# A change to a kernel

A Trainium2 kernel in raw Bass for eight cores. Each change is traced through the code before it is run; then its result is given, and at the end why.

## The inputs

From the reference program:

~~~python
D_MODEL = 1024
BATCH = 16
SEQ = 2048
DEPTH = 1
DEC_BATCH = 16
DEC_SEQ = 32
PAST_LEN = 2048
CHUNK = 64
D_RNN = 1024
N_RNN_HEADS = 16
RNN_HEAD_DIM = D_RNN // N_RNN_HEADS
CONV_W = 4
LRU_C = 8.0
D_GMLP = 1024
N_GMLP_GROUPS = 8
GMLP_GROUP_DIM = D_GMLP // N_GMLP_GROUPS
MLP_CHUNK = 128
D_FF = ((8 * D_MODEL // 3 + 255) // 256) * 256
D_IN = 2 * D_RNN + 2 * D_GMLP + 2 * D_MODEL
EPS = 1e-6
kernel_name = "hawk_gmlp_parallel_streaming_encoder"
def setup_inputs(seed: int = 0) -> dict:
    key = jax.random.key(seed)
    ks = jax.random.split(key, 32)
    f32 = jnp.float32
    def nrm(k, shape, scale):
        return jax.random.normal(k, shape, f32) * scale
    def gain(k, shape):
        return 1.0 + 0.05 * jax.random.normal(k, shape, f32)
    a0 = jax.random.uniform(ks[11], (DEPTH, D_RNN), f32, 0.9, 0.999)
    sp = -jnp.log(a0) / LRU_C
    lam = -jnp.log(jnp.expm1(sp))
    return {
        "x_prompt": nrm(ks[0], (BATCH, SEQ, D_MODEL), 1.0),
        "x_sample": nrm(ks[1], (DEC_BATCH, DEC_SEQ, D_MODEL), 1.0),
        "state_rglru_h": nrm(ks[2], (DEPTH, DEC_BATCH, D_RNN), 0.5),
        "state_rglru_conv": nrm(ks[3], (DEPTH, DEC_BATCH, CONV_W - 1, D_RNN), 1.0),
        "g_pre_mix": gain(ks[4], (DEPTH, D_MODEL)),
        "w_in": nrm(ks[5], (DEPTH, D_MODEL, D_IN), D_MODEL ** -0.5),
        "conv_w": nrm(ks[6], (DEPTH, CONV_W, D_RNN), CONV_W ** -0.5),
        "conv_b": nrm(ks[7], (DEPTH, D_RNN), 0.01),
        "w_a": nrm(ks[8], (DEPTH, N_RNN_HEADS, RNN_HEAD_DIM, RNN_HEAD_DIM), RNN_HEAD_DIM ** -0.5),
        "b_a": nrm(ks[9], (DEPTH, N_RNN_HEADS, RNN_HEAD_DIM), 0.01),
        "w_x": nrm(ks[10], (DEPTH, N_RNN_HEADS, RNN_HEAD_DIM, RNN_HEAD_DIM), RNN_HEAD_DIM ** -0.5),
        "b_x": nrm(ks[12], (DEPTH, N_RNN_HEADS, RNN_HEAD_DIM), 0.01),
        "lam": lam,
        "w_br_a": nrm(ks[13], (DEPTH, D_RNN, D_MODEL), D_RNN ** -0.5),
        "ln_g": gain(ks[14], (DEPTH, D_GMLP)),
        "ln_b": nrm(ks[15], (DEPTH, D_GMLP), 0.01),
        "w_s": nrm(ks[16], (DEPTH, N_GMLP_GROUPS, MLP_CHUNK, MLP_CHUNK), MLP_CHUNK ** -0.5),
        "b_s": gain(ks[17], (DEPTH, N_GMLP_GROUPS, MLP_CHUNK)),
        "w_br_b": nrm(ks[18], (DEPTH, D_GMLP, D_MODEL), D_GMLP ** -0.5),
        "w_out": nrm(ks[19], (DEPTH, D_MODEL, D_MODEL), D_MODEL ** -0.5),
        "g_post_mix": gain(ks[20], (DEPTH, D_MODEL)),
        "g_pre_ffn": gain(ks[21], (DEPTH, D_MODEL)),
        "w_ffn_in": nrm(ks[22], (DEPTH, D_MODEL, 2 * D_FF), D_MODEL ** -0.5),
        "w_ffn_out": nrm(ks[23], (DEPTH, D_FF, D_MODEL), D_FF ** -0.5),
        "g_post_ffn": gain(ks[24], (DEPTH, D_MODEL)),
    }
~~~

## The kernel

This version passes the check below. Parts that the changes do not touch are left out, as marked.

~~~python
import contextlib
from collections import deque
import numpy as np
import concourse.bass as bass
import concourse.mybir as mybir
from concourse.bass_utils import run_bass_kernel_spmd
F32 = mybir.dt.float32
BF16 = mybir.dt.bfloat16
AF = mybir.ActivationFunctionType
ALU = mybir.AluOpType
NCORES = 8
D = 1024
NCH = 8
DFF = 2816
NFF = 22
# ... lines 16 to 22 left out
V_GPM, V_GPF, V_CB, V_BA, V_BX, V_LAM, V_CW, V_LNG = 0, 1, 2, 3, 4, 5, 6, 10
NVEC = 11
R_GPM, R_GPF, R_LNG, R_LNB, R_BS = 0, 1, 2, 3, 4
NROW = 5
def piece_table():
# ... lines 28 to 40 left out
    add("ma", [("w_in", 0, 8, 4 * D + 256 * h, 256) for h in range(4)])
    add("ba", [("w_br_a", 0, 8, 256 * h, 256) for h in range(4)])
    add("out", [("w_out", 4 * kh, 4, 512 * n, 512) for n in range(2) for kh in range(2)])
    add("fg", [("w_ffn_in", 0, 8, 256 * q, 256) for q in range(NFF // 2)])
    add("fu", [("w_ffn_in", 0, 8, DFF + 256 * q, 256) for q in range(NFF // 2)])
    add("fo", [("w_ffn_out", 4 * r, 4 if r < 5 else 2, 512 * n, 512) for n in range(2) for r in range(6)])
    return tab, ids
PIECES, PID = piece_table()
# ... lines 49 to 72 left out
class Prog:
# ... lines 74 to 88 left out
    def op(self, eng, fn, reads=(), writes=(), dma_sem=None, serial=False, cost=100.0, table=None, kb=0.0):
# ... lines 90 to 130 left out
        if dma_sem is not None:
            self.free[eng] = start + (570.0 if eng == "pool" else 60.0)
            self.dma_order.append(o)
            busy = self.dma_free > start
# ... lines 135 to 138 left out
            else:
                at = max(self.act_dma if eng == "act" else self.sp_dma, start)
                at += kb * self.DMA_NS * (2 if (busy if eng == "act" else self.pool_dma > at) else 1)
# ... lines 142 to 209 left out
class Stage:
    __slots__ = ("key", "fn", "needs", "after", "pe", "nb", "acq", "idle")
    def __init__(self, key, fn, needs, after, pe, nb, acq, idle):
# ... lines 213 to 215 left out
        self.needs = needs
        self.after = after
        self.pe = pe
        self.nb = nb
        self.acq = acq
class Tile:
    def __init__(self, b, t0, nchunk, samp, last):
# ... lines 223 to 229 left out
        self.subs = [(s, 128, s * 128) for s in range(nchunk)]
        if samp:
            self.subs.append((nchunk, 64, self.np_))
        self.nchunk = nchunk
def make_tiles():
    plan = [[4, 4, 4, 4], [4, 3, 3, 3, 3]]
    tiles = []
    for b, cs in enumerate(plan):
        t = 0
        for i, n in enumerate(cs):
            end = i == len(cs) - 1
# ... lines 241 to 245 left out
def build_program():
# ... lines 247 to 256 left out
    vecs_in = din("vecs", [128, NVEC, NCH])
# ... lines 258 to 266 left out
    cs_o = dout("cs", [128, NCH, 2, 3])
# ... lines 268 to 272 left out
    with contextlib.ExitStack() as es:
# ... lines 274 to 280 left out
        xnT2 = sb("xnT", [128, 2, NCH, TMAX], BF16)
# ... lines 282 to 300 left out
        ffT = sb("ffT", [128, NFF, TMAX], BF16)
# ... lines 302 to 304 left out
        xsb = [ffT[:, 12 + 2 * i:14 + 2 * i, :].rearrange("p j t -> p (j t)") for i in range(4)]
# ... lines 306 to 311 left out
        def c_xsb(i):
            return [("ffT", 12 + 2 * i), ("ffT", 13 + 2 * i)]
# ... lines 314 to 322 left out
        vecs = sb("vecs_sb", [128, NVEC, NCH])
# ... lines 324 to 334 left out
        ps = es.enter_context(nc.psum_tensor("ps", [128, 8, 512], F32))
        psb = ps[:].bitcast(BF16)
# ... lines 337 to 347 left out
        def record(P, plan):
# ... lines 349 to 354 left out
            def act(fn, n, reads, writes, ptr=0, table=None):
                P.op("act", fn, reads, writes, cost=170.0 + 0.833 * n + 80.0 * ptr, table=table)
# ... lines 357 to 366 left out
            busy = set()
            def bank():
                at = P.free["pe"]
                b = min((b for b in range(8) if b not in busy),
                        key=lambda b: (max(at, P.idle_from(("ps", b))), (b ^ 1) not in busy, P.idle_from(("ps", b ^ 1)), b))
                busy.add(b)
                return b
            def pair():
                b = min((b for b in range(0, 8, 2) if b not in busy and b + 1 not in busy),
                        key=lambda b: max(P.idle_from(("ps", b)), P.idle_from(("ps", b + 1))))
                busy.update((b, b + 1))
                return b
            def banks_at(n):
                if n == "pair":
                    ts = [max(P.idle_from(("ps", b)), P.idle_from(("ps", b + 1))) for b in range(0, 8, 2)
                          if b not in busy and b + 1 not in busy]
                    return min(ts) if ts else None
                ts = sorted(P.idle_from(("ps", b)) for b in range(8) if b not in busy)
# ... lines 385 to 402 left out
            def load(pid):
# ... lines 404 to 406 left out
                if pid in cached:
                    dma("sp", lambda e: e.dma_start(out=wring[:, slot, 0:n], in_=wsc[pid, :, 0:n]), ring_sems[slot], n / 4,
                        [("wsc", pid)], [("wr", slot)])
                    return
                dma("pool", lambda e: e.dma_start(out=wring[:, slot, 0:n], in_=wall[pid, :, 0:n]), cast_sems[slot], n / 2,
                    (), [("wr", slot)])
# ... lines 413 to 416 left out
            def fill():
# ... lines 418 to 421 left out
                while wo and P.ready([("wr", wo[0])]) <= at and ("xl", 1, 3) in done:
                    copy_back(wo.popleft())
                while free and W["next"] < most and P.idle_from(("wr", free[0])) <= at:
                    load(stream[W["next"]])
                    W["next"] += 1
            def copy_back(slot):
                pid, n = todo_wo.pop(slot)
                dma("sp", lambda e: e.dma_start(out=wsc[pid, :, 0:n], in_=wring[:, slot, 0:n]), wo_sems[slot], n / 4,
                    [("wr", slot)], [("wsc", pid)])
# ... lines 431 to 461 left out
            def su_vin():
                cdma(lambda e: e.dma_start(out=vecs[:], in_=vecs_in), writes=[("vecs",)])
            def su_decay():
                dve(lambda e: e.tensor_scalar(out=vecs[:, V_BA:V_BX + 1, :], in0=vecs[:, V_BA:V_BX + 1, :],
                                              scalar1=0.5, scalar2=None, op0=ALU.mult), 16, [("vecs",)], [("vecs",)])
                lam = vecs[:, V_LAM, :]
                act(lambda e: e.activation(out=cneg[:], in_=lam, func=AF.Abs), 8, [("vecs",)], [("cneg",)])
                act(lambda e: e.activation(out=cneg[:], in_=cneg[:], func=AF.Exp, scale=-1.0), 8, [("cneg",)], [("cneg",)], table="exp")
                act(lambda e: e.activation(out=cneg[:], in_=cneg[:], func=AF.Ln, bias=1.0), 8, [("cneg",)], [("cneg",)], table="ln")
                dve(lambda e: e.tensor_scalar(out=hcn[:], in0=lam, scalar1=-1.0, scalar2=0.0, op0=ALU.mult, op1=ALU.max),
                    8, [("vecs",)], [("hcn",)])
# ... lines 473 to 476 left out
            def su_gates_in():
                for dst, cn, src, c0, jj in gate_in:
                    cdma(lambda e, src=src, c0=c0: e.dma_start(out=ffF[:, c0:c0 + 512].rearrange("p (c j) -> p c j", c=NCH), in_=src),
                         reads=[("wr", 6)], writes=[("ffT", j) for j in jj], kb=256, eng="sp")
# ... lines 481 to 497 left out
            def su_spat_in():
                cdma(lambda e: e.dma_start(out=wst, in_=wst_in), reads=[("wr", 7)], writes=c_wst, kb=512, eng="sp")
# ... lines 500 to 510 left out
            def su_wsum():
                for h in range(3):
# ... lines 513 to 521 left out
                    busy.discard(b)
            def su_add():
                for g0, n in ((0, 3), (3, 3), (6, 2)):
# ... lines 525 to 528 left out
                    pv = ps[:, b, 0:160 * n].rearrange("p (g q) -> p g q", g=n)
                    dve(lambda e, g0=g0, n=n, pv=pv: e.tensor_copy(out=add2[:, g0:g0 + n, :], in_=pv[:, :, 0:128]), 128 * n,
                        [("ps", b)], [("add2",)])
                    dve(lambda e, g0=g0, n=n, pv=pv: e.tensor_copy(out=add2s[:, g0:g0 + n, :], in_=pv[:, :, 128:160]), 32 * n,
                        [("ps", b)], [("add2s",)])
                    busy.discard(b)
# ... lines 535 to 538 left out
                    cdma(lambda e, gb=gb, row=row: e.dma_start(out=gb[:], in_=rows_in[row].partition_broadcast(128)), writes=[(cn,)], eng="sp", kb=512)
            def rstd(ss, PT, eps, ss2=None):
                r = stat()
                if ss2 is None:
                    pool(lambda e: e.tensor_scalar(out=stats[0:PT, r:r + 1], in0=stats[0:PT, ss:ss + 1],
                                                   scalar1=eps, scalar2=None, op0=ALU.add), 1, [("st", ss)], [("st", r)])
                else:
                    pool(lambda e: e.tensor_scalar(out=stats[0:PT, r:r + 1], in0=stats[0:PT, ss:ss + 1],
                                                   scalar1=stats[0:PT, ss2:ss2 + 1], scalar2=epsc[0:PT, :], op0=ALU.add, op1=ALU.add),
                         100, [("st", ss), ("st", ss2), ("epsc",)], [("st", r)])
                r2 = stat()
                pool(lambda e: e.tensor_tensor(out=stats[0:PT, r2:r2 + 1], in0=stats[0:PT, r:r + 1], in1=nhalf[0:PT, :], op=ALU.pow),
                     180, [("st", r), ("nhalf",)], [("st", r2)])
                return r2
            def norm_sq(src, PT, cells, xb):
                ss = stat()
                act(lambda e: e.activation(out=xb[0][0:PT, :], in_=src, func=AF.Square, scale=1.0 / 32, accum_out=stats[0:PT, ss:ss + 1]),
                    1250, cells, [("st", ss)] + xb[1])
                return rstd(ss, PT, EPS)
            def norm_scale(src, PT, cells, r, xb, eng="act"):
                if eng == "dve":
                    dve(lambda e: e.tensor_scalar(out=xb[0][0:PT, :], in0=src, scalar1=stats[0:PT, r:r + 1], scalar2=None, op0=ALU.mult),
                        1024, cells + [("st", r)], xb[1], per=0.65)
                    return
                act(lambda e: e.activation(out=xb[0][0:PT, :], in_=src, func=AF.Copy, scale=stats[0:PT, r:r + 1]),
                    1024, cells + [("st", r)], xb[1], ptr=1)
            def norm_T(xb, PT):
                b = bank()
                for c in range(NCH):
                    mm(lambda e, c=c: e.transpose(out=psb[:, b, c * 128:c * 128 + PT], in_=xb[0][0:PT, c * 128:(c + 1) * 128],
                                                  identity=identb[0:PT, 0:PT]), 140, xb[1] + [("identb",)], [("ps", b)])
                return b
            def norm_E(b, PT, col, vec, dstT, dcell):
                dve(lambda e: e.tensor_tensor(
                    out=dstT[:, :, col:col + PT], in0=psb[:, b, :].rearrange("p (c t) -> p c t", c=NCH)[:, :, 0:PT],
                    in1=vecs[:, vec, :].unsqueeze(2).to_broadcast([128, NCH, PT]), op=ALU.mult), 1024,
                    [("ps", b), ("vecs",)], [dcell])
                busy.discard(b)
            def x_rows(T, s):
                if s < T.nchunk:
                    r0 = T.t0 + s * 128
                    return xp[T.b, r0:r0 + 128, :]
                return xs_in
            def y_rows(T, s):
                if s < T.nchunk:
                    r0 = T.t0 + s * 128
                    return yp[T.b, r0:r0 + 128, :]
                return ys
            streams = {}
            unit_g = {}
            def put(name, key, fn, needs=(), after=(), pe=False, nb=0, acq=(), idle=None):
                into.setdefault(name, deque()).append(Stage(key, fn, needs, after, pe, nb, acq, idle))
            WOVEN = "xa xae cv xcb gate gev gex gin ga gae scan u ue sp spe mg sig mx brx mix".split()
            def weave(parts):
                for n in {n: None for part in parts for n in part}:
# ... lines 594 to 601 left out
            def tile_stages(t):
                T = tiles[t]
                np_, nt, nch = T.np_, T.nt, T.nchunk
                ns = len(T.subs)
                pns = len(tiles[t - 1].subs) if t else 0
# ... lines 607 to 611 left out
                nns = len(tiles[ahead].subs) if ahead else 0
                G = {}
                B = {}
# ... lines 615 to 642 left out
                def fm(wv, m, rhsT, cells, slot):
                    b = bank()
                    for k in range(NCH):
                        mm(lambda e, k=k: e.matmul(ps[:, b, 0:nt], lhsT=wv[:, k, m * 128:(m + 1) * 128], rhs=rhsT[:, k, 0:nt],
                                                   start=(k == 0), stop=(k == NCH - 1)), nt, [("wr", slot)] + cells, [("ps", b)])
                    return b
                def proj(kind, c, rhsT, cells):
# ... lines 650 to 652 left out
                    B[kind, c] = fm(wv, c % 2, rhsT, cells, slot)
                    if c % 2 == 1 and mi == M - 1:
                        release(slot)
                def ps_of(*key):
                    return lambda: [("ps", B[key])]
                final = t == NT - 1
                xnT = xnT2[:, t % 2]
                xnc = [("xnT", t % 2, s) for s in range(ns)]
                if final:
                    hnT, hnc = vnm[1 - vi][:].rearrange("p (c t) -> p c t", t=TMAX), [("vn", 1 - vi, s) for s in range(4)]
                else:
                    hi = t % 2 if t == NT - 2 else (t + 1) % 2
                    hnT, hnc = xnT2[:, hi], [("xnT", hi, s) for s in range(4)]
# ... lines 666 to 672 left out
                else:
# ... lines 674 to 677 left out
                    hb = [(xsb[i], c_xsb(i)) for i in range(4)]
                def x_src(s):
                    if t == 0:
                        return x1[0:T.subs[s][1], s, :], c_x1(s)
                    if t == 1 and s >= 2:
                        return hgf[:, s - 2, :], [("hgT", c) for c in range(4 * s - 8, 4 * s - 4)]
                    i = G["xin", s]
                    return xin[0:T.subs[s][1], i, :], [("xin", i)]
                def xl(s):
                    PT = T.subs[s][1]
                    if t == 0:
                        dma("sp" if s % 2 == 0 else "act", lambda e: e.dma_start(out=x1[0:PT, s, :], in_=x_rows(T, s)), x1_sems[s], 512, (),
                            c_x1(s))
                        return
                    if t == 1:
                        if s < 2:
                            G["xin", s] = rotn("xin", 2)
                        ap, cell = x_src(s)
                        dma("sp", lambda e: e.dma_start(out=ap, in_=x_rows(T, s)), (xin_sems if s < 2 else x1_sems)[s], 512,
                            [("wr", 4 if s < 2 else 5)], cell)
                        return
                    i = rotn("xin", 2)
                    G["xin", s] = i
                    dma("sp", lambda e: e.dma_start(out=xin[0:PT, i, :], in_=x_rows(T, s)), xin_sems[i], 512, (), [("xin", i)])
                def xsq(s):
                    ap, cell = x_src(s)
                    G["xr", s] = norm_sq(ap, T.subs[s][1], cell, (xsb[s], c_xsb(s)))
                def xsc(s):
                    ap, cell = x_src(s)
                    norm_scale(ap, T.subs[s][1], cell, G["xr", s], (xsb[s], c_xsb(s)), "dve" if t == 0 and s % 2 == 0 else "act")
                def xtr(s):
                    B["xt", s] = norm_T((xsb[s], c_xsb(s)), T.subs[s][1])
                def xte(s):
                    if t == 0 and s == 3:
                        b, h = B["xt", s], NCH // 2
                        pv = psb[:, b, :].rearrange("p (c t) -> p c t", c=NCH)
                        for c in range(h, NCH):
                            act(lambda e, c=c: e.activation(out=xnT[:, c, 384:512], in_=pv[:, c, :], func=AF.Copy, scale=vecs[:, V_GPM, c:c + 1]),
# ... lines 716 to 722 stand in the diff
                def xr(s):
                    PT = T.subs[s][1]
                    dma("sp", lambda e: e.dma_start(out=xflat[s][0:PT, :], in_=x_rows(T, s)), xf_sems[s] if final else x1_sems[s], 512, (), cells_x[s])
                def xl_ok(s):
                    if not prev:
                        return [("xtr", 0, 3)]
                    return [("gate", pu, 7)] + ([("mix", 0, 1), ("mix", 1, 1)] if pu == 1 else [])
                for s in range(ns):
                    put("xl", ("xl", t, s), lambda s=s: xl(s), needs=[("wr", 4 if s < 2 else 5)] if t == 1 else (),
                        idle=lambda s=s: [("xin", (rot.get("xin", 0)) % 2)] if t != 1 else [],
                        after=[("xsc", t, s - 2)] if s >= 2 and t > 1 else (([("xsc", t - 1, pns - 2 + s)] if t > 1 else []) + xl_ok(s) if t else []))
                    put("xsq", ("xsq", t, s), lambda s=s: xsq(s), needs=lambda s=s: x_src(s)[1],
                        after=[("xl", t, s)] + ([("xtr", t - 1, pns - 1)] if t else [("su_vecs",)])
                        + ([("fo", t - 3, 11), ("hnt", t - 3, len(tiles[t - 3].subs) - 1)] if t > 2 else [])
                        + ([("mix", 1, 3)] if pu == 1 else []))
                    put("xsc", ("xsc", t, s), lambda s=s: xsc(s), needs=lambda s=s: [("st", G["xr", s])], after=[("xsq", t, s)])
                    put("xtr", ("xtr", t, s), lambda s=s: xtr(s), needs=lambda s=s: c_xsb(s), pe=True, nb=1,
                        after=[("xsc", t, s)] + ([("mb", pu, 0)] if prev else []))
                    put("xte", ("xte", t, s), lambda s=s: xte(s), needs=ps_of("xt", s), after=[("xtr", t, s)] + ([("ma", t - 2, 7)] if t > 1 else []) + ([("fin", t - 3, NFF - 1)] if t > 2 else [])
)
# ... lines 743 to 749 stand in the diff
                    pool(lambda e: e.memset(hist[:], 0.0), 24, (), [("hist", c) for c in range(NCH)])
                if T.first:
                    put("init", ("init", t), init, after=[("states", t - 1)] if t else [])
                started = [("init", t)] if T.first else []
                def sview(i):
                    return xa[:, i, 3 + np_:3 + np_ + 70].rearrange("p (b w) -> p b w", w=35)
                def xae(c):
                    b = B["xa", c]
                    i = rotn("xa", 2)
                    G["xa", c] = i
                    pool(lambda e: e.tensor_copy(out=xa[:, i, 0:3], in_=hist[:, c, :]), 3, [("hist", c)], [("xah", i)])
                    if T.samp:
                        sv = sview(i)
                        pool(lambda e: e.tensor_copy(out=sv[:, :, 0:3], in_=hists[:, c, :, :]), 6, [("hists",), ("xa", i)], [("xah", i)])
                    act(lambda e: e.activation(out=xa[:, i, 3:3 + np_], in_=ps[:, b, 0:np_], func=AF.Copy), np_, [("ps", b)], [("xa", i)])
                    if T.samp:
                        act(lambda e: e.activation(out=sv[:, :, 3:35], in_=samp3(ps[:, b, :]), func=AF.Copy), 64,
                            [("ps", b), ("xah", i)], [("xa", i)])
                    busy.discard(b)
                def cv(c):
                    i = G["xa", c]
                    f = rotn("xcf", 3)
                    G["xcf", c] = f
# ... lines 773 to 776 left out
                    for dst, win, n in segs:
                        dve(lambda e, dst=dst, win=win: e.tensor_scalar(
                            out=dst, in0=win(0), scalar1=vecs[:, V_CW, c:c + 1], scalar2=vecs[:, V_CB, c:c + 1],
                            op0=ALU.mult, op1=ALU.add), n, [("xa", i), ("xah", i), ("vecs",)], [("xcf", f)], per=0.75)
                        for k in range(1, 4):
                            dve(lambda e, k=k, dst=dst, win=win: e.scalar_tensor_tensor(
                                out=dst, in0=win(k), scalar=vecs[:, V_CW + k, c:c + 1], in1=dst, op0=ALU.mult, op1=ALU.add), n,
                                [("xa", i), ("xah", i), ("vecs",), ("xcf", f)], [("xcf", f)], per=1.17)
# ... lines 785 to 787 left out
                def xcb_(c):
# ... lines 789 to 791 left out
                    act(lambda e: e.activation(out=xcb[:, i, 0:nt], in_=xcf[:, f, 0:nt], func=AF.Copy), nt, [("xcf", f)], [("xcb", i)])
                def gate(c):
                    i = G["xcb", c]
                    B["gr", c], B["gi", c] = bank(), bank()
                    for nm, w, cn in (("gr", wab, "wab"), ("gi", wxb, "wxb")):
                        b = B[nm, c]
                        mm(lambda e, b=b, w=w: e.matmul(ps[:, b, 0:nt], lhsT=w[:, c, :], rhs=xcb[:, i, 0:nt], start=True, stop=True), nt,
                           [(cn,), ("xcb", i)], [("ps", b)])
                def gev(c):
                    br, bi = B["gr", c], B["gi", c]
# ... lines 802 to 805 left out
                    act(lambda e: e.activation(out=E, in_=ps[:, br, 0:nt], func=AF.Tanh, scale=0.5, bias=vecs[:, V_BA, c:c + 1]), nt,
                        [("ps", br), ("vecs",)], [("chE", j)], ptr=1)
                    act(lambda e: e.activation(out=I, in_=ps[:, bi, 0:nt], func=AF.Tanh, scale=0.5, bias=vecs[:, V_BX, c:c + 1]), nt,
                        [("ps", bi), ("vecs",)], [("chI", j)], ptr=1)
                    busy.discard(br)
                    busy.discard(bi)
                def gex(c):
                    j = G["ch", c]
                    E, A = chE[:, j, 0:nt], chA[:, j, 0:nt]
                    act(lambda e: e.activation(out=A, in_=E, func=AF.Exp, scale=hcn[:, c:c + 1], bias=hcn[:, c:c + 1]), nt,
                        [("chE", j), ("hcn",)], [("chA", j)], ptr=2, table="exp")
                    act(lambda e: e.activation(out=E, in_=E, func=AF.Exp, scale=cneg[:, c:c + 1], bias=cneg[:, c:c + 1]), nt,
# ... lines 818 to 823 left out
                def sqrt(js):
                    for j in js:
                        act(lambda e, j=j: e.activation(out=chE[:, j, 0:nt], in_=chE[:, j, 0:nt], func=AF.Sqrt, scale=-0.25, bias=0.25), nt,
# ... lines 827 to 846 left out
                def gelu(c, kind, buf):
                    b = B[kind, c]
# ... lines 849 to 852 left out
                    busy.discard(b)
# ... lines 854 to 860 left out
                for c in range(NCH):
                    put("xa", ("xa", t, c), lambda c=c: proj("xa", c, xnT, xn_cells), needs=lambda: xn_cells, pe=True, nb=1, acq=pids("xa", c),
                        after=xn_ok + started + back("cv", c, 2) + ([("v", 0, 0)] if t == 0 and c > 1 else []))
                    put("xae", ("xae", t, c), lambda c=c: xae(c), needs=ps_of("xa", c),
# ... lines 865 to 869 left out
                    put("gate", ("gate", t, c), lambda c=c: gate(c), needs=lambda c=c: [("xcb", G["xcb", c])], pe=True, nb=2,
                        after=[("xcb", t, c)] + back("scan", c, 4) + ([("su_gates",)] if t == 0 else []))
                    put("gev", ("gev", t, c), lambda c=c: gev(c), needs=lambda c=c: [("ps", B["gi", c])], after=[("gate", t, c)])
                    put("gex", ("gex", t, c), lambda c=c: gex(c), needs=lambda c=c: [("chE", G["ch", c])],
                        after=[("gev", t, c)] + ([("su_decay",)] if t == 0 else []))
                    put("gin", ("gin", t, c), lambda c=c: gin(c), needs=lambda c=c: [("chI", G["ch", c])], after=[("gev", t, c)])
                    if upos(c) % 4 == 3 or M == 2 and upos(c) == 1:
                        put("sqrt", ("sqrt", mem[0], sq_of(c)), lambda c=c: sqrt([GU["ch", i] for i in range(max(0, upos(c) - 3), upos(c) + 1)
                                                                                   if M == 1 or upos(c) != 3 or i > 1]),
                            needs=lambda c=c: [("chE", G["ch", c])], after=[("gex", t, c)])
                    put("ga", ("ga", t, c), lambda c=c: proj("ga", c, xnT, xn_cells), needs=lambda: xn_cells, pe=True, nb=1, acq=pids("ga", c),
                        after=xn_ok + back("scan", c, 2) + ([("xa", 0, 1)] if t == 0 else []))
                    put("gae", ("gae", t, c), lambda c=c: gelu(c, "ga", gga), needs=ps_of("ga", c),
                        after=[("ga", t, c)] + back("scan", c, 2))
                    put("scan", ("scan", t, c), lambda c=c: scan(c), needs=lambda c=c: [("chE", G["ch", c]), ("gga", G["gga", c])],
                        after=[("sqrt", mem[0], sq_of(c)), ("gin", t, c), ("gae", t, c)] + ([("ln2", 0, 3)] if t == 1 else []) + ([("ba", pu, 7)] if prev else []))
                put("states", ("states", t), states, after=[("scan", t, 7), ("cv", t, 7)])
                gvb, c_gv = (x1, lambda i, n: [("x1", i, 2 * n), ("x1", i, 2 * n + 1)]) if t == 0 else (gv, lambda i, n: [("gvh", i, n)])
                def v(s, ns_):
                    _, PT, col = T.subs[s]
                    if s == 0 and mi == 0:
                        GU["wv"] = (GU["wv"] if 0 not in ns_ else []) + [acquire(p) for n in ns_ for p in PID["v"][2 * n:2 * n + 2]]
                    for n in ns_:
                        b = bank()
                        B["v", s, n] = b
                        for k in range(NCH):
# ... lines 896 to 902 stand in the diff
                def ve(s, n):
                    PT = T.subs[s][1]
                    b = B["v", s, n]
                    if n == 0:
                        G["gv", s] = rotn("gv", 2) if t else s
                    i = G["gv", s]
                    act(lambda e: e.activation(out=gvb[0:PT, i, n * 512:(n + 1) * 512], in_=ps[0:PT, b, :], func=AF.Gelu_apprx_tanh), 512,
                        [("ps", b)], c_gv(i, n), table="gelu")
                    busy.discard(b)
                def vb(s, n):
                    PT = T.subs[s][1]
                    i = G["gv", s]
                    dve(lambda e: e.bn_stats(out=st6[0:PT, s if t == 0 else 4 + i, n, :], in_=gvb[0:PT, i, n * 512:(n + 1) * 512]), 512, c_gv(i, n), [("st6", s if t == 0 else 4 + i, n)])
                def ln(s):
                    PT = T.subs[s][1]
                    i = G["gv", s]
                    dve(lambda e: e.bn_aggr(out=mvt[0:PT, s if t == 0 else 4 + i, :], in_=st6[0:PT, s if t == 0 else 4 + i].rearrange("p a b -> p (a b)")), 60,
                        [("st6", s if t == 0 else 4 + i, 0), ("st6", s if t == 0 else 4 + i, 1)], [("mvt", s if t == 0 else 4 + i)])
                    va = stat()
                    pool(lambda e: e.tensor_copy(out=stats[0:PT, va:va + 1], in_=mvt[0:PT, s if t == 0 else 4 + i, 1:2]), 1, [("mvt", s if t == 0 else 4 + i)], [("st", va)])
                    G["vr", s] = rstd(va, PT, EPS)
                def ln2(s):
                    PT = T.subs[s][1]
# ... lines 926 to 932 left out
                    if samp:
                        act(lambda e: e.activation(out=vn[0:PT, s, :], in_=gv[0:PT, i, :], func=AF.Copy), 1024, [("gvh", i, 0), ("gvh", i, 1)], [("vn", vi, s)])
                def vout(s):
                    PT = T.subs[s][1]
# ... lines 937 to 947 left out
                def sp(g):
                    b = bank()
                    B["sp", g] = b
                    for s, PT, col in T.subs:
# ... lines 952 to 957 left out
                def spe(g):
                    b = B["sp", g]
                    u = G["gu", g]
                    pv = ps[:, b, :]
                    dve(lambda e: e.scalar_tensor_tensor(
                        out=chunks(pv), in0=chunks(pv), scalar=vecs[:, V_LNG, g:g + 1],
                        in1=add2[:, g, :].unsqueeze(1).to_broadcast([128, nch, 128]), op0=ALU.mult, op1=ALU.add), np_,
                        [("ps", b), ("vecs",), ("add2",)], [("ps", b)], per=1.17)
                    if T.samp:
                        dve(lambda e: e.scalar_tensor_tensor(
                            out=samp3(pv), in0=samp3(pv), scalar=vecs[:, V_LNG, g:g + 1],
                            in1=add2s[:, g, :].unsqueeze(1).to_broadcast([128, 2, DEC]), op0=ALU.mult, op1=ALU.add), 64,
                            [("ps", b), ("vecs",), ("add2s",)], [("ps", b)])
                    dve(lambda e: e.tensor_tensor(out=gsT_[:, g, 0:nt], in0=pv[:, 0:nt], in1=gu[:, u, 0:nt], op=ALU.mult), nt,
                        [("ps", b), ("gu", u)], [c_gs(g)])
                    busy.discard(b)
                if t == 0:
                    for n in range(2):
                        for s in range(ns):
                            put("v", ("v" if n else "vh", t, s), lambda s=s, n=n: v(s, [n]), needs=lambda s=s: [xnc[s]], pe=True, nb=1,
                                acq=PID["v"][2 * n:2 * n + 2] if s == 0 else (), after=[("xte", t, ns - 1), ("u", t, 1)])
                            put("ve", ("ve", t, s, n), lambda s=s, n=n: ve(s, n), needs=ps_of("v", s, n), after=[("v" if n else "vh", t, s)])
                            put("vb", ("vb", t, s, n), lambda s=s, n=n: vb(s, n), needs=lambda s=s, n=n: c_gv(s, n), after=[("ve", t, s, n)])
                for s in range(ns):
                    two = [("ln2", t, s - 2)] if s >= 2 else []
                    if t:
                      put("v", ("v", t, s), lambda s=s: v(s, [0, 1]), needs=lambda s=s: [xnc[s]], pe=True, nb=2, acq=PID["v"] if s == 0 and mi == 0 else (),
                        after=[("xte", t, s)] + ([("ma", pu, 4)] if prev else []) + two
                        + ([("out", t - 2, 0)] if prev else []) + ([("mix", 1, 5)] if pu == 1 else [])
                        + ([("fb", t - 3, len(tiles[t - 3].subs) - 1)] if t > 2 else []))
                    for n in range(2 if t else 0):
                        put("ve", ("ve", t, s, n), lambda s=s, n=n: ve(s, n), needs=ps_of("v", s, n), after=[("v", t, s)] + two)
# ... lines 990 to 992 left out
                    put("ln2", ("ln2", t, s), lambda s=s: ln2(s), needs=lambda s=s: [("st", G["vr", s])],
                        after=[("ln", t, s)] + ([("out", t - 2, len(tiles[t - 2].subs) - 1)] if t > 1 else []))
# ... lines 995 to 998 left out
                for g in range(NCH):
                    put("u", ("u", t, g), lambda g=g: proj("u", g, xnT, xn_cells), needs=lambda: xn_cells, pe=True, nb=1, acq=pids("u", g),
                        after=xn_ok + back("spe", g, 2) + ([("ga", 0, 1)] if t == 0 else []))
                    put("ue", ("ue", t, g), lambda g=g: gelu(g, "u", gu), needs=ps_of("u", g),
                        after=[("u", t, g)] + back("spe", g, 2))
                    put("sp", ("sp", t, g), lambda g=g: sp(g), needs=lambda: vn_cells + [("wsT",), ("wsS",)], pe=True, nb=1,
                        after=[("ln2", t, ns - 1), ("u", t, g)] + ([("bb", pu, 7)] if prev else []) + ([("su_spat",)] if t == 0 else []))
                    put("spe", ("spe", t, g), lambda g=g: spe(g), needs=lambda g=g: [("ps", B["sp", g]), ("gu", G["gu", g])],
# ... lines 1007 to 1017 left out
                else:
# ... lines 1019 to 1022 left out
                    early += [(ffF[:, 3072 + 512 * i:3584 + 512 * i], c_xsb(i)) for i in range(4)]
# ... lines 1024 to 1031 left out
                def sig(p):
                    br, c = seq[p]
                    b = B["m" + br, c]
                    i = rotn("tsig", 3)
                    G["ts", p] = i
                    act(lambda e: e.activation(out=tsg[i][0][:, 0:nt], in_=ps[:, b, 0:nt], func=AF.Tanh, scale=0.5), nt,
                        [("ps", b)], tsg[i][1])
                    busy.discard(b)
                def brx(p):
                    br, c = seq[p]
                    b = B["b" + br, c]
# ... lines 1043 to 1046 left out
                    busy.discard(b)
# ... lines 1048 to 1051 left out
                for (br, c), p in sorted(pos.items(), key=lambda z: z[1]):
                    mk, bk = "m" + br, "b" + br
                    srcT, cells, okey = (gsT_, gs_cells, ("spe", t, 7)) if br == "b" else (hgT_, hg_cells, ("scan", t, 7))
                    put("mg", (mk, t, c), lambda c=c, mk=mk: proj(mk, c, xnT, xn_cells), needs=lambda: xn_cells, pe=True, nb=1, acq=pids(mk, c),
                        after=xn_ok + ([okey] if prev or br == "a" else [])
                        + ([("scan", t, 7), ("fo", t - 2, 11)] if final else [("fo", t - 2, 11)] if t > 1 else [("su_add",), ("v", 1, 0)]) + earlier(p, 3))
                    put("sig", ("sig", t, p), lambda p=p: sig(p), needs=ps_of(mk, c), after=[(mk, t, c)])
                    put("mx", (bk, t, c), lambda c=c, bk=bk, srcT=srcT, cells=cells: proj(bk, c, srcT, cells),
                        needs=lambda cells=cells: cells, pe=True, nb=1, acq=pids(bk, c), after=[okey, (mk, t, c)] + frees(p) + ([] if prev else [("ln2", mem[-1], 3)]))
                    put("brx", ("brx", t, p), lambda p=p: brx(p), needs=lambda p=p, bk=bk, c=c: [("ps", B[bk, c])] + tsg[G["ts", p]][1],
# ... lines 1062 to 1066 left out
                def out(s):
                    _, PT, col = T.subs[s]
# ... lines 1069 to 1071 left out
                    B["out", s] = pr
                    for n in range(2):
                        for k in range(NCH):
                            slot, wv = G["wo"][2 * n + k // 4]
                            mm(lambda e, k=k, n=n, wv=wv: e.matmul(ps[0:PT, pr + n, :], lhsT=mixT[:, k, col:col + PT], rhs=wv[:, k % 4, :],
                                                                  start=(k == 0), stop=(k == NCH - 1)), 512,
                               [("wr", slot)] + mix_cells, [("ps", pr + n)])
# ... lines 1079 to 1081 left out
                def pna(s):
                    PT = T.subs[s][1]
                    pr = B["out", s]
                    ss = stat()
                    act(lambda e: e.activation(out=hb[s][0][0:PT, :].rearrange("p (a b) -> p a b", a=2), in_=ps[0:PT, pr:pr + 2, :],
                                               func=AF.Square, scale=1.0 / 32, accum_out=stats[0:PT, ss:ss + 1]), 1220,
# ... lines 1088 to 1093 left out
                def pnb(s, n):
                    PT = T.subs[s][1]
                    b, r = B["out", s] + n, G["pnr", s]
# ... lines 1097 to 1100 left out
                    busy.discard(b)
                def hna(s):
                    PT = T.subs[s][1]
                    G["hr", s] = norm_sq(xflat[s][0:PT, :], PT, cells_x[s], hb[s])
                def hnb(s):
                    PT = T.subs[s][1]
                    norm_scale(xflat[s][0:PT, :], PT, cells_x[s], G["hr", s], hb[s])
                def hnt(s):
                    B["ht", s] = norm_T(hb[s], T.subs[s][1])
                def hte(s):
                    norm_E(B["ht", s], T.subs[s][1], T.subs[s][2], V_GPF, hnT, hnc[s])
                hn_ok = [("ma", t + 1, 7)] if t + 2 < NT else []
                ff_ok = ([("mix", t + 1, 7)] if t + 2 < NT else []) + ([("xtr", ahead, nns - 1)] if ahead else [])
                for s in range(ns):
                    put("out", ("out", t, s), lambda s=s: out(s), needs=lambda s=s: mix_cells + cells_x[s], pe=True, nb="pair", acq=PID["out"] if s == 0 else (),
                        after=[("mix", t, 7), ("xr", t, s)] + ([("xtr", ahead, min(s, nns - 1))] if ahead else [])
                        + ([("fo", t - 1, 11)] if t and not final else []))
                    put("pna", ("pna", t, s), lambda s=s: pna(s), needs=lambda s=s: [("ps", B["out", s] + 1)],
                        after=[("out", t, s)] + ([("xtr", ahead, min(s, nns - 1))] if ahead else []))
# ... lines 1120 to 1124 left out
                    put("hnt", ("hnt", t, s), lambda s=s: hnt(s), needs=lambda s=s: hb[s][1], pe=True, nb=1, after=[("hnb", t, s)] + hn_ok)
                    put("hte", ("hte", t, s), lambda s=s: hte(s), needs=ps_of("ht", s),
                        after=[("hnt", t, s)] + ([("fin", t - 1, NFF - 1)] if t and not final else []))
                hn_cells = hnc[0:ns]
                def fin(j):
# ... lines 1130 to 1132 left out
                    for w in ("fg", "fu"):
                        slot, wv = G[w]
                        B[w, j] = fm(wv, j % 2, hnT, hn_cells, slot)
# ... lines 1136 to 1138 left out
                def fia(j):
                    b = B["fg", j]
                    i = rotn("sgt", 2)
                    G["sg", j] = i
                    act(lambda e: e.activation(out=sgt[:, i, 0:nt], in_=ps[:, b, 0:nt], func=AF.Tanh, scale=0.5), nt, [("ps", b)], [("sgt", i)])
                def fie(j):
                    bg, bu, i = B["fg", j], B["fu", j], G["sg", j]
# ... lines 1146 to 1149 left out
                    busy.discard(bg)
                    busy.discard(bu)
                def fo(q):
                    n, r = q // 6, q % 6
                    if r == 0:
                        for s in range(ns):
                            B["fo", n, s] = bank()
                    slot, wv = acquire(PID["fo"][q])
                    for s, PT, col in T.subs:
                        b = B["fo", n, s]
                        for kk in range(4 if r < 5 else 2):
                            j = 4 * r + kk
                            mm(lambda e, j=j, kk=kk, b=b, PT=PT, col=col: e.matmul(
                                ps[0:PT, b, :], lhsT=ffT[:, j, col:col + PT], rhs=wv[:, kk, :], start=(j == 0), stop=(j == NFF - 1)), 512,
                                [("wr", slot), ("ffT", j)], [("ps", b)])
                    release(slot)
                def fo_last(s):
                    if s == 0:
                        G["fo1"] = [acquire(PID["fo"][6 + r]) for r in range(6)]
                    b = B["fo", 1, s] = bank()
                    _, PT, col = T.subs[s]
                    for j in range(NFF):
                        slot, wv = G["fo1"][j // 4]
                        mm(lambda e, j=j, wv=wv: e.matmul(ps[0:PT, b, :], lhsT=ffT[:, j, col:col + PT], rhs=wv[:, j % 4, :],
                                                          start=(j == 0), stop=(j == NFF - 1)), 512, [("wr", slot), ("ffT", j)], [("ps", b)])
# ... lines 1175 to 1177 left out
                def sq_half(s, b):
                    PT = T.subs[s][1]
                    ss = stat()
                    act(lambda e: e.activation(out=sgt[0:PT, s % 2, :], in_=ps[0:PT, b, :], func=AF.Square, scale=1.0 / 32,
                                               accum_out=stats[0:PT, ss:ss + 1]), 740, [("ps", b)], [("st", ss), ("sgt", s % 2), ("ps", b)])
                    return ss
                def ev0(s):
                    PT = T.subs[s][1]
                    b = B["fo", 0, s]
# ... lines 1187 to 1189 left out
                    busy.discard(b)
                def fa(s):
                    PT = T.subs[s][1]
                    b = B["fo", 1, s]
# ... lines 1194 to 1197 left out
                def fb(s):
                    PT = T.subs[s][1]
                    b, r = B["fo", 1, s], G["fr", s]
# ... lines 1201 to 1206 left out
                    busy.discard(b)
                def yst(s, n):
                    PT = T.subs[s][1]
# ... lines 1210 to 1212 left out
                for j in range(NFF):
                    put("f", ("fin", t, j), lambda j=j: fin(j), needs=lambda: hn_cells, pe=True, nb=2, acq=pids("fg", j) + pids("fu", j),
                        after=[("hte", t, ns - 1)] + ff_ok + ([("fie", t, j - 2)] if j >= 2 else []))
                    put("fia", ("fia", t, j), lambda j=j: fia(j), needs=ps_of("fg", j), after=[("fin", t, j)] + ([("fie", t, j - 2)] if j >= 2 else []))
                    put("fie", ("fie", t, j), lambda j=j: fie(j), needs=lambda j=j: [("ps", B["fu", j]), ("sgt", G["sg", j])], after=[("fia", t, j)])
                for q in range(6 if final else 12):
                    r = q % 6
                    put("f", ("fo", t, q), lambda q=q: fo(q), needs=lambda r=r: [("ffT", j) for j in range(4 * r, min(4 * r + 4, NFF))], pe=True,
                        nb=ns if r == 0 else 0, acq=[PID["fo"][q]],
                        after=[("fie", t, min(4 * r + 3, NFF - 1))] + ([("gvd", ahead)] if ahead and q == 6 else []))
                for s in range(ns if final else 0):
                    put("f", ("fo", t, 6 + s), lambda s=s: fo_last(s), needs=[("ffT", NFF - 1)], pe=True, nb=1,
                        acq=PID["fo"][6:12] if s == 0 else (), after=[("ev0", t, s)])
                for s in range(ns):
                    put("ev0", ("ev0", t, s), lambda s=s: ev0(s), needs=ps_of("fo", 0, s),
                        after=[("fo", t, 5)] + ([("gvd", ahead)] if ahead else []) + ([("fb", t - 1, pns - 1)] if t else []))
                    put("fa", ("fa", t, s), lambda s=s: fa(s), needs=ps_of("fo", 1, s), after=[("fo", t, 6 + s if final else 11), ("ev0", t, s)])
# ... lines 1230 to 1236 left out
            ENG = {n: e for e, ns_ in (
                ("pe", "hnt xtr gate out xa sup sp mg mx v ga u f"),
                ("act", "pna hna hnb xcb xae gev gex sqrt sig fia ve gae ue xsc xsq fa su_decay su_vin"),
                ("dve", "hte xte pnb brx fie gin scan cv ln ln2 vb spe ev0 fb su_gates su_spat"),
# ... lines 1241 to 1245 left out
            FIRST = {"v", "ve", "vb", "ln", "ln2", "sp", "spe", "ue", "u", "ga", "xtr", "xsq", "xsc", "xte"}
            done = set()
            def keep_warm(until):
                wait = until - P.free["pe"]
                spare = [b for b in range(8) if b not in busy and P.idle_from(("ps", b)) <= P.free["pe"]]
# ... lines 1251 to 1269 left out
            put("su_vin", ("su_vin",), su_vin, after=[("xl", 0, 1)])
            put("su_decay", ("su_decay",), su_decay, needs=[("vecs",)], after=[("xae", 0, 1), ("su_vin",)])
            put("su_in", ("su_gates_in",), su_gates_in, needs=[("wr", 6)], after=[("xl", 1, 3)])
            put("su_gates", ("su_gates",), su_gates, needs=[("ffT", 5), ("ffT", 7)], after=[("su_gates_in",), ("xte", 0, 3)])
            put("su_in", ("su_spat_in",), su_spat_in, needs=[("wr", 7)], after=[("su_gates_in",), ("xl", 1, 3), ("su_zero",)])
            put("su_spat", ("su_spat",), su_spat, needs=c_wst, after=[("su_spat_in",)])
            put("sup", ("su_wsum",), su_wsum, needs=c_wst + [("sgt", 0)], pe=True, nb=3, after=[("su_spat",)])
            put("sup", ("su_add",), su_add, needs=c_addl + c_addr, pe=True, nb=3, after=[("su_wsum",)])
# ... lines 1278 to 1289 left out
            def offer(st):
# ... lines 1291 to 1295 left out
                rb = banks_at(st.nb)
# ... lines 1297 to 1299 left out
                if st.acq:
# ... lines 1301 to 1307 left out
                    for j, pid in enumerate(late):
                        kb = PIECES[pid][2] * PIECES[pid][4] / (4 if pid in cached else 2)
                        at = max(at, P.idle_from(("wr", free[j]))) + kb * P.DMA_NS
                        r = max(r, at + P.DMA_LAT)
                    for pid in st.acq:
                        if have[pid]:
                            r = max(r, P.ready([("wr", have[pid][0])]))
# ... lines 1315 to 1346 left out
def make_in_maps(inputs):
# ... lines 1348 to 1354 left out
    vecs = np.stack([fm(g[n][0].reshape(-1)) for n in ("g_pre_mix", "g_pre_ffn", "conv_b", "b_a", "b_x", "lam")]
# ... lines 1356 to 1358 left out
    shared = {"wall": wall, "vecs": f(vecs), "rows": f(rows), "wst": f(g["w_s"][0].transpose(2, 0, 1)),
# ... lines 1360 to 1370 left out
def unpack(R):
# ... lines 1372 to 1378 left out
    new_conv_sample = cat([a.transpose(2, 3, 1, 0).reshape(2, 3, D) for a in get("cs")])[None]
# ... lines 1380 to 1386 left out
~~~

## The check

Each version is built for the chip and then run in the instruction-level simulator with its race detector on. The run must end, and the outputs must be finite and agree with the reference within bounds. A version can fail by a data race, a semaphore race, a deadlock, NaN or inf, wrong values, a read of memory that it has not written, or a refusal by the build. The simulator fills memory that was never written with NaN and refuses most reads of bytes that still belong to an earlier tile.

## Change 1, to the kernel above

~~~diff
--- before.py
+++ after.py
@@ -716,7 +716,7 @@
                                 128, [("ps", b), ("vecs",)], [("xnh",)])
                         dve(lambda e: e.tensor_tensor(out=xnT[:, 0:h, 384:512], in0=pv[:, 0:h, :],
                                                       in1=vecs[:, V_GPM, 0:h].unsqueeze(2).to_broadcast([128, h, 128]), op=ALU.mult), 512,
-                            [("ps", b), ("vecs",), ("xnh",)], [xnc[s]])
+                            [("ps", b), ("vecs",)], [xnc[s]])
                         busy.discard(b)
                         return
                     norm_E(B["xt", s], T.subs[s][1], T.subs[s][2], V_GPM, xnT, xnc[s])
@@ -743,7 +743,7 @@
                     put("xr", ("xr", t, s), lambda s=s: xr(s), idle=lambda s=s: cells_x[s],
                         after=[("scan", t, 7), ("cv", t, 7), ("xsc", t, ns - 1)] if final else
                         [("yst", t - 1, min(s, pns - 1))] if t else [("bb" if s < 2 else "ba", UNITS[0][-1], 7)])
-                xn_cells = xnc
+                xn_cells = xnc + ([("xnh",)] if t == 0 else [])
                 xn_ok = [("xte", t, ns - 1)] + ([("ma", pu, 4)] if prev else [])
                 def init():
                     pool(lambda e: e.memset(hst[:], 0.0), 8, (), [("hst", c) for c in range(NCH)])
@@ -896,7 +896,7 @@
                             slot, wv = GU["wv"][2 * n + k // 4]
                             mm(lambda e, k=k, wv=wv, b=b: e.matmul(ps[0:PT, b, :], lhsT=xnT[:, k, col:col + PT], rhs=wv[:, k % 4, :],
                                                                   start=(k == 0), stop=(k == NCH - 1)), 512,
-                               [("wr", slot), xnc[s]], [("ps", b)])
+                               [("wr", slot), xnc[s]] + ([("xnh",)] if t == 0 and s == 3 else []), [("ps", b)])
                     if s == ns - 1 and mi == M - 1:
                         for slot, _ in GU["wv"]:
                             release(slot)
~~~

### Trace

1. The diff, hunk by hunk.
- Hunk 1, `xte` for t = 0, s = 3: the DVE `tensor_tensor` loses `("xnh",)` from its reads. It touches PSUM bank `b = B["xt", 3]`, `vecs` and `xnT[:, 0:4, 384:512]`.
- Hunk 2: `xn_cells` gains `("xnh",)` for tile 0. It feeds `proj` and the stage `needs` of xa, ga, u, ma and mb.
- Hunk 3: the `v` matmuls for t = 0, s = 3 gain `("xnh",)` as a read.
No shape, address or instruction changes; only dependency cells move.

2. The accesses in `xte(3)`, with NCH = 8 and h = 4. `pv = psb[:, b, :]` viewed as 8 chunks of 128 bf16: 1024 elements, 2048 bytes, the whole bank b on all 128 partitions.
- ACT, c = 4: reads bytes 1024..1279 of the bank, writes `xnT[:, 4, 384:512]`.
- ACT, c = 5 and 6: bytes 1280..1535 and 1536..1791.
- ACT, c = 7: bytes 1792..2047, writes `xnT[:, 7, 384:512]`.
Each has reads `[("ps", b), ("vecs",)]` and writes `[("xnh",)]`.
- DVE: `in0=pv[:, 0:h, :]`, bytes 0..1023 of the same bank, writes `xnT[:, 0:4, 384:512]` under `xnc[3]`.
The bytes are disjoint, the bank and all four quadrants are shared.

3. What the removed read did before. The DVE op read `("xnh",)`, written by the four ACT ops, so it waited for their completion. That had two effects: `xnc[3]` stood for both halves of the columns, and the ACT reads of bank b were finished before the DVE read began. Each effect is tested separately.

4. First effect: do readers of `xnT[:, 4:8, 384:512]` still wait on ACT? Tile 0 has plan 4 chunks, so ns = 4, nt = 512 and sub 3 has col = 384.
- `fm` reads `rhsT[:, k, 0:nt]` for k = 0..7 with `[("wr", slot)] + cells`; for xa, ga, u, ma and mb `cells` is `xn_cells`, which now holds `("xnh",)`.
- `v(3, ·)` reads `xnT[:, k, 384:512]` for k = 0..7 and now lists `("xnh",)`; `v(0..2)` read columns 0..383 only.
- `xn_ok = [("xte", t, ns - 1)]` and the `v` stage's `("xte", t, ns - 1)` place the writers before these readers in the record.
The SBUF read-after-write is carried over by hunks 2 and 3.

5. Later overwrites of those bytes. For t = 0, `hi = (t + 1) % 2 = 1`, so `hnT` is the other half. Slot 0 is rewritten by `hte` of tile 1 and `xte` of tile 2 under `("xnT", 0, 3)`. The tile-0 matmuls read both `("xnT", 0, 3)` and `("xnh",)`, so a later writer waits for matmuls that themselves waited for ACT. The order holds through that chain.

6. Reuse of bank b after `busy.discard(b)`. All five ops still list `("ps", b)` as a read, and the next matmul writes `[("ps", b)]`. Hunk 1 leaves these cells as they were.

7. Second effect: does anything still keep DVE off bank b while ACT reads it? The cells shared between the ACT ops and the DVE op are now `("ps", b)` and `("vecs",)`, both in the read lists of both sides. The writes are `("xnh",)` and `xnc[3]`, different cells. Both sides wait on the same producer, the last of the eight transposes in `norm_T` that write `("ps", b)`. Once that completes, ACT starts c = 4 and DVE starts its 512-element read together. By the kernel's own cost, each ACT op is 170 + 0.833 × 128 ≈ 277, four of them about 1100, a window that covers the DVE op unless DVE is held by other work.

8. The body of `Prog.op` (lines 90 to 130) is left out, so its handling of two readers is not printed. The printed code declares bank exclusion by hand: `sq_half` only reads `ps[0:PT, b, :]`, yet lists `("ps", b)` among its writes. `xte` carries no such entry after hunk 1.

9. Is a read against a read a fault? The Trainium skill, "PSUM — Partial Sum Buffer", states that two different engines on one bank × quadrant collide, a ScalarE read with a VectorE read included, even on disjoint columns. It adds that the hardware does not arbitrate, and that colliding readers mostly get wrong data. The pair in step 7 is that case: ACT on bytes 1024..2047 and DVE on bytes 0..1023 of one bank, all quadrants, with no semaphore between them.

10. Hang or refusal? The added edges run from ACT ops to matmuls recorded later, so no cycle forms. No operand or allocation changes, which gives the build nothing new to reject.

11. Weighing. The data dependencies on `xnT` close in steps 4 and 5. The missing order between the ACT and DVE reads of bank `B["xt", 3]` exists on every schedule and is met early, in tile 0, before any output. Wrong values would only follow from it. The remaining doubt is the unprinted `Prog.op`. The forecast is a PSUM bank conflict reported as a data race.

Verdict before the run: it fails with a data race (chance of passing: 25 in 100).

### Result

The version failed with a data race.

~~~text
PsumBankConflict: PSUM bank conflict (core 0): Activation READ(ps) and the earlier DVE READ(ps) both use PSUM bank 3, partitions 0-31, and nothing orders them: the earlier instruction is DVE instruction #9 and engine Activation is only synchronized with DVE instructions through #7.
Prior Instruction I-15723 : DVE TensorTensor out=[dt.bfloat16@xnT_set+384:[[8192, 128], [512, 4], [1, 128]]] in=[dt.bfloat16@ps_set+3072:[[8192, 128], [1, 512]], dt.float32@vecs_sb_set:[[88, 128], [1, 4], [0, 128]]] op=AluOpType.mult  update:S[s_dve]++1
Current Instruction I-12565 : ACT Activation out=[dt.bfloat16@xnT_set+2432:[[8192, 128], [1, 128]]] in=[dt.bfloat16@ps_set+3584:[[8192, 128], [1, 128]], 0, dt.float32@vecs_sb_set+4:[[88, 128], [1, 1]], 0] func=ActivationFunctionType.Copy  update:S[s_act]++1
~~~

## Why change 1 failed

Another version passed the same check. Against the failing version:

~~~diff
--- before.py
+++ after.py
@@ -562,9 +562,9 @@
                     return
                 act(lambda e: e.activation(out=xb[0][0:PT, :], in_=src, func=AF.Copy, scale=stats[0:PT, r:r + 1]),
                     1024, cells + [("st", r)], xb[1], ptr=1)
-            def norm_T(xb, PT):
+            def norm_T(xb, PT, cs=range(NCH)):
                 b = bank()
-                for c in range(NCH):
+                for c in cs:
                     mm(lambda e, c=c: e.transpose(out=psb[:, b, c * 128:c * 128 + PT], in_=xb[0][0:PT, c * 128:(c + 1) * 128],
                                                   identity=identb[0:PT, 0:PT]), 140, xb[1] + [("identb",)], [("ps", b)])
                 return b
@@ -706,18 +706,22 @@
                     ap, cell = x_src(s)
                     norm_scale(ap, T.subs[s][1], cell, G["xr", s], (xsb[s], c_xsb(s)), "dve" if t == 0 and s % 2 == 0 else "act")
                 def xtr(s):
+                    if t == 0 and s == 3:
+                        B["xt", s] = [norm_T((xsb[s], c_xsb(s)), T.subs[s][1], range(h, h + 4)) for h in (0, 4)]
+                        return
                     B["xt", s] = norm_T((xsb[s], c_xsb(s)), T.subs[s][1])
                 def xte(s):
                     if t == 0 and s == 3:
-                        b, h = B["xt", s], NCH // 2
-                        pv = psb[:, b, :].rearrange("p (c t) -> p c t", c=NCH)
+                        (b, b2), h = B["xt", s], NCH // 2
+                        pv, pv2 = (psb[:, z, :].rearrange("p (c t) -> p c t", c=NCH) for z in (b, b2))
                         for c in range(h, NCH):
-                            act(lambda e, c=c: e.activation(out=xnT[:, c, 384:512], in_=pv[:, c, :], func=AF.Copy, scale=vecs[:, V_GPM, c:c + 1]),
-                                128, [("ps", b), ("vecs",)], [("xnh",)])
+                            act(lambda e, c=c: e.activation(out=xnT[:, c, 384:512], in_=pv2[:, c, :], func=AF.Copy, scale=vecs[:, V_GPM, c:c + 1]),
+                                128, [("ps", b2), ("vecs",)], [("xnh",)])
                         dve(lambda e: e.tensor_tensor(out=xnT[:, 0:h, 384:512], in0=pv[:, 0:h, :],
                                                       in1=vecs[:, V_GPM, 0:h].unsqueeze(2).to_broadcast([128, h, 128]), op=ALU.mult), 512,
                             [("ps", b), ("vecs",)], [xnc[s]])
                         busy.discard(b)
+                        busy.discard(b2)
                         return
                     norm_E(B["xt", s], T.subs[s][1], T.subs[s][2], V_GPM, xnT, xnc[s])
                 def xr(s):
@@ -736,9 +740,9 @@
                         + ([("fo", t - 3, 11), ("hnt", t - 3, len(tiles[t - 3].subs) - 1)] if t > 2 else [])
                         + ([("mix", 1, 3)] if pu == 1 else []))
                     put("xsc", ("xsc", t, s), lambda s=s: xsc(s), needs=lambda s=s: [("st", G["xr", s])], after=[("xsq", t, s)])
-                    put("xtr", ("xtr", t, s), lambda s=s: xtr(s), needs=lambda s=s: c_xsb(s), pe=True, nb=1,
+                    put("xtr", ("xtr", t, s), lambda s=s: xtr(s), needs=lambda s=s: c_xsb(s), pe=True, nb=2 if t == 0 and s == 3 else 1,
                         after=[("xsc", t, s)] + ([("mb", pu, 0)] if prev else []))
-                    put("xte", ("xte", t, s), lambda s=s: xte(s), needs=ps_of("xt", s), after=[("xtr", t, s)] + ([("ma", t - 2, 7)] if t > 1 else []) + ([("fin", t - 3, NFF - 1)] if t > 2 else [])
+                    put("xte", ("xte", t, s), lambda s=s: xte(s), needs=lambda s=s: [("ps", B["xt", s][1] if t == 0 and s == 3 else B["xt", s])], after=[("xtr", t, s)] + ([("su_vin",)] if t == 0 else []) + ([("ma", t - 2, 7)] if t > 1 else []) + ([("fin", t - 3, NFF - 1)] if t > 2 else [])
 )
                     put("xr", ("xr", t, s), lambda s=s: xr(s), idle=lambda s=s: cells_x[s],
                         after=[("scan", t, 7), ("cv", t, 7), ("xsc", t, ns - 1)] if final else
~~~

The message names both reads of `xte` for t = 0, s = 3. DVE reads `ps_set+3072` (bank 3 × 1024 bf16), 512 elements: `pv[:, 0:h, :]`. ACT reads `ps_set+3584` = 3072 + 4 × 128, chunk c = 4, and writes `xnT_set+2432` = 4 × 512 + 384. The columns are disjoint; the bank is the same.

The rule comes from the Trainium skill, "PSUM — Partial Sum Buffer", and the message agrees with it: two engines on one bank × quadrant must be ordered, reads against reads included.

In the original kernel the DVE op read `("xnh",)`, which the four ACT copies write, so it ran after them. Change 1 dropped that cell. Both sides then shared only read cells. DVE #9 ran first, while ACT was synchronized with DVE only through #7.

The passing version cures this. `xtr` calls `norm_T` twice, with `range(h, h + 4)` for h = 0 and 4. `bank()` marks its pick with `busy.add(b)`, so `b2` differs from `b`. ACT reads `pv2` under `("ps", b2)`, DVE keeps `b`, and `nb=2` asks for two banks. The printed cells still set no order between the two sides, but they no longer share a bank.

A chip would be harmed where the reads overlap: the same skill page reports `PSUM_COLLISION`, status 1004 and wrong read data (this kernel on a chip: not run).

The trace in hindsight. Steps 7 and 9 decided it: only read cells remained shared, and read against read on one bank collides.

Step 8 left `Prog.op` open; the result settles that it put no order between these two readers. Step 7's "the last of the eight transposes" as the common wait, and its overlap estimate, rested partly on left-out lines (the ACT cost is printed, the DVE cost is not); the message shows only that DVE came first and unordered. Step 4's nt = 512 rested on partly left-out `Tile` lines. Steps 4 and 5 are supported, since the passing version keeps the same `("xnh",)` cells. The trace named no second fault.

To carry over. When a change removes a dependency cell between two engines' ops, check whether it also kept them apart on a PSUM bank: two readers of disjoint columns in one bank × quadrant still need an order, or separate banks or quadrants.
